# A change to a kernel

A Trainium2 kernel in raw Bass. Each change is traced through the code before it is run; then its result is given, and at the end why.

## The inputs

From the reference program:

~~~python
D_MODEL = 1024
BATCH = 1
SEQ = 512
DEPTH = 2
MLA_HEADS = 8
MLA_Q_LORA = 256
MLA_KV_LORA = 128
MLA_NOPE = 64
MLA_ROPE = 32
MLA_V = 64
MLA_WIDTH = MLA_HEADS * MLA_V
DIFF_HEADS = 4
DIFF_HEAD_DIM = 64
DIFF_WIDTH = DIFF_HEADS * 2 * DIFF_HEAD_DIM
DIFF_ROT = DIFF_HEAD_DIM // 4
ROPE_THETA = 500000.0
Q_BLOCK = 128
DEEPNORM_ALPHA = (2 * DEPTH) ** 0.25
DEEPNORM_BETA = (8 * DEPTH) ** -0.25
LN_EPS = 1e-5
RMS_EPS = 1e-6
IN_SPLITS = (MLA_Q_LORA, MLA_KV_LORA, MLA_ROPE, MLA_WIDTH,
             DIFF_WIDTH, DIFF_WIDTH, DIFF_WIDTH, DIFF_WIDTH, 2 * D_MODEL)
IN_COLS = sum(IN_SPLITS)
SSM_WIDTH = 512
SSM_GROUP = 16
SSM_GROUPS = SSM_WIDTH // SSM_GROUP
SSM_STATE = 64
LOG_DT_MIN = math.log(1e-3)
LOG_DT_MAX = math.log(1e-1)
ATTN_HEADS = 8
HEAD_DIM = 64
ATTN_WIDTH = ATTN_HEADS * HEAD_DIM
D_FF = 2816
FFN_RES = 0.5
N_SUB = 3
IN_WIDTH = SSM_WIDTH + 3 * ATTN_WIDTH + ATTN_HEADS + 2 * D_MODEL
_drawn_inputs = setup_inputs
def setup_inputs(seed=0):
    out = dict(first_inputs(seed))
    for name, value in second_inputs(seed + 1).items():
        if name != "x":
            out[name + "_2"] = value
    return out
def setup_inputs(seed=0):
    import zlib
    import numpy as np
    out = dict(_drawn_inputs(seed))
    spreads = {}
    factors = {'g_q': 8.0,
     'w_q_up': 3.417,
     'g_kv': 8.0,
     'w_kv_up': 3.075,
     'diff_lambda': 2.829,
     'g_diff': 8.0,
     'w_branch_a': 3.06,
     'b_merge': 8.0,
     'mod_b_2': 2.9,
     'norm_pre_2': 4.306,
     'norm_post_2': 5.621,
     'ssm_a_re_2': 200.0,
     'ssm_a_im_2': 65.64,
     'ssm_log_dt_2': 80.832,
     'ssm_b_re_2': 118.52,
     'ssm_b_im_2': 114.736,
     'ssm_c_re_2': 126.632,
     'ssm_c_im_2': 125.856}
    for name, (base, spread) in spreads.items():
        noise = np.random.default_rng([zlib.crc32(name.encode()), seed]).standard_normal(out[name].shape)
        drawn = base * np.exp(spread * noise) if base else spread * noise
        out[name] = __import__('jax').numpy.asarray(drawn.astype(out[name].dtype))
    for name, factor in factors.items():
        out[name] = (out[name] * factor).astype(out[name].dtype)
    return out
~~~

## The kernel

This version passes the check below. Parts that the changes do not touch are left out, as marked.

~~~python
import math
import numpy as np
import concourse.bass as bass
from concourse import mybir
from contextlib import ExitStack
F32 = mybir.dt.float32
F32R = mybir.dt.float32r
ALU = mybir.AluOpType
ACT = mybir.ActivationFunctionType
AX = mybir.AxisListType
P = 128
D = 1024
T = 512
DEPTH = 2
KT = D // P
TT = T // P
# ... lines 17 to 35 left out
SW, SG, SN, SP_ = 512, 16, 16, 64
NG = SW // SG
# ... lines 38 to 45 left out
CH = 8
NC = T // CH
# ... lines 48 to 85 left out
        own.hi_done, own.lo_done, own.used = sem("w_hi_done"), sem("w_lo_done"), sem("w_used")
# ... lines 87 to 90 left out
        self.ring = ring.signals(self.sem)
# ... lines 92 to 114 left out
    nc.tensor.matmul(out, wl, xh, start=start, stop=False)
    nc.tensor.matmul(out, wh, xl, start=False, stop=False)
    return nc.tensor.matmul(out, wh, xh, start=False, stop=stop)
# ... lines 118 to 120 left out
def values(nc, pe, ring, b0, xh, xl, out, after=None):
# ... lines 122 to 142 left out
        last = nc.tensor.matmul(out[r, 0:P], weight, x[:, g * P:(g + 1) * P], start=start, stop=stop)
# ... lines 144 to 147 left out
        last = nc.tensor.matmul(out[:, g * P:(g + 1) * P], one_row, r, start=True, stop=True)
# ... lines 149 to 151 left out
        last = nc.tensor.matmul(out[:, t * P:(t + 1) * P], r[:, t:t + 1].broadcast_to([P, P]), ident, start=True, stop=True)
    return last
def first_block(nc, block, mem, consts, own, prev, after, bank, xT, xh, xl, l, w_in, g_q, w_q_up, g_kv, w_kv_up,
# ... lines 155 to 157 left out
    ring, evac, s_x, sem = own.ring, own.evac, own.x_ready, own.sem
# ... lines 159 to 179 left out
    SG = mem("SG", [P, 2 * TT, T], F32)
# ... lines 181 to 232 left out
    B_QD, B_KD, B_UP, B_VD, B_GA, B_GB, B_F = 4, 8, 12, 16, 20, 24, 28
    B_T = B_F + 3 * NG1
    B_BB = B_T + 3
    B_OUT = B_BB + NG1 + 1 + 4 * (KT - NG1 - 1)
# ... lines 237 to 269 left out
    before = [max((d for d in range(i) if slot_of[d] is not None and slot_of[d] == slot_of[i]), default=-1) for i in range(NCH)]
    load_at, at = [], 0
    for i in range(NCH):
# ... lines 273 to 276 left out
        at = max(at, first if before[i] < 0 else chunk_at[before[i]] + 9)
# ... lines 278 to 286 left out
    used, turn = [0] * 8, {}
# ... lines 288 to 361 left out
    own.used, own.end, own.spreads, own.s_spread = used, B_END, 2 + HD, s_spread
# ... lines 363 to 365 left out
    def free(pe, label):
        b, k = turn[label]
        if k:
            pe.wait_ge(evac[b], k)
        elif prev is not None:
            pe.wait_ge(prev.evac[b], prev.used[b])
        return bank[b]
    def held(label):
        return bank[turn[label][0]]
    def read(ins, label):
        return ins.then_inc(evac[turn[label][0]], 1)
    def wait_read(eng, label):
        b, k = turn[label]
        eng.wait_ge(evac[b], k + 1)
# ... lines 380 to 388 left out
    def _(sp):
# ... lines 390 to 428 left out
        if prev is None:
            sp.dma_start(tables[:, :], big[:, :]).then_inc(s_tab, 16)
            for i in range(4):
                part = slice(i * 256, i * 256 + 256)
# ... lines 433 to 472 left out
    def _(pe):
        def weights(n, s):
            pe.wait_ge(ring.lo_done, n + 1)
            return ring.hi[s], ring.lo[s]
        def product(out, n, s, kt, x, x_lo, wait=None, m=P):
            wh, wl = weights(n, s)
            for k in range(kt):
                if wait is not None:
                    pe.wait_ge(wait, k + 1)
                c = slice(k * P, k * P + m)
                last = mm3(nc, out, wh[:, c], wl[:, c], x[:, k, :], x_lo[:, k, :], k == 0, k == kt - 1)
# ... lines 484 to 494 left out
        for k in range(KT):
            pe.wait_ge(s_x, k + 1)
            for s in range(3):
                wh, wl = weights(s, s)
                c = slice(k * P, (k + 1) * P)
                last = mm3(nc, banks[s], wh[:, c], wl[:, c], xh[:, k, :], xl[:, k, :], k == 0, k == KT - 1)
                if k == KT - 1:
                    last.then_inc(ring.used, 1)
        product(free(pe, ("lat", 3)), 3, 3, KT, xh, xl).then_inc(ring.used, 1)
# ... lines 504 to 516 left out
        def swap(i, src, rot, rows=slice(0, P)):
            out = free(pe, ("r", i))
            nc.tensor.matmul(out[rows, :], rot[rows, rows], src, start=True, stop=True).then_inc(s_rotated, 1)
        for s in range(4):
            n = B_QD + s
            product(free(pe, ("qd", s)), n, s, KT, xh, xl).then_inc(ring.used, 1)
# ... lines 523 to 534 left out
        for s in range(4):
            n = B_KD + s
            product(free(pe, ("kd", s)), n, s, KT, xh, xl).then_inc(ring.used, 1)
            wait_read(pe, ("qd", s))
            swap(s, QD[:, s, :], rot_d)
        for b in range(2):
            wh, wl = weights(B_UP + b, b)
            pe.wait_ge(s_cn, 2)
            for h in range(4 * b, 4 * b + 4):
                out = free(pe, ("qh", h))
                for k in range(2):
                    c = slice(k * 384 + (h % 4) * QK, k * 384 + (h % 4) * QK + QK)
                    last = mm3(nc, out[0:QK, :], wh[:, c], wl[:, c], cnh[:, k, :], cnl[:, k, :], k == 0, k == 1)
            last.then_inc(ring.used, 1)
            for s in range(4):
# ... lines 550 to 552 left out
                else:
                    wait_read(pe, ("qh", s))
                    swap(8 + s, QT[NOPE:QK, s, :], rot_a, slice(NOPE, QK))
        wh, wl = weights(B_UP + 2, 2)
        pe.wait_ge(s_cn, 3)
        for h in range(HA):
            if h >= 4:
                wait_read(pe, ("qh", h))
                swap(8 + h, QT[NOPE:QK, h, :], rot_a, slice(NOPE, QK))
            c = slice(h * NOPE, (h + 1) * NOPE)
            last = mm3(nc, free(pe, ("kh", h))[0:NOPE, :], wh[:, c], wl[:, c], cnh[:, 2, :], cnl[:, 2, :], True, True)
            last.then_inc(s_up if h < HA - 1 else ring.used, 1)
        wh, wl = weights(B_UP + 3, 3)
        for t in range(TT):
            c = slice(t * P, (t + 1) * P)
            out = free(pe, ("va", t))
            nc.tensor.matmul(out[:, :], cnh[:, 2, c], wl[:, 0:AW], start=True, stop=False)
            nc.tensor.matmul(out[:, :], cnl[:, 2, c], wh[:, 0:AW], start=False, stop=False)
            last = nc.tensor.matmul(out[:, :], cnh[:, 2, c], wh[:, 0:AW], start=False, stop=True)
# ... lines 572 to 575 left out
        values(nc, pe, ring, B_VD, xh, xl, lambda t: free(pe, ("vd", t)), lambda b: mod_turns(B_VD + b))
        def fill(n):
            kind, m = filler(n)
            x, x_lo, kt = {"ba": (YAh, YAl, 4), "bb": (YBh, YBl, 4)}.get(kind, (xh, xl, KT))
# ... lines 580 to 601 left out
        def attend_a(i, keys):
# ... lines 603 to 608 left out
            c = slice(q * P, (q + 1) * P)
            for k in keys:
                for side in range(2):
                    h, r = 2 * p + side, slice(side * VH, side * VH + VH)
# ... lines 613 to 627 left out
        def scores_d(j):
# ... lines 629 to 631 left out
            for m in range(2):
                r = slice(m * DH, (m + 1) * DH)
# ... lines 634 to 683 left out
        for k, s in [(k, s) for k in range(KT - 2) for s in range(4)] + [(k, s) for s in range(4) for k in (KT - 2, KT - 1)]:
            if s == 0:
                pe.wait_ge(s_m, k + 1)
            for s in (s,):
                wh, wl = weights(B_OUT + s, (B_OUT + s) % 4) if k == 0 else (ring.hi[(B_OUT + s) % 4], ring.lo[(B_OUT + s) % 4])
                cc = slice(k * P, (k + 1) * P)
                last = mm3(nc, banks[s], wh[:, cc], wl[:, cc], MH[k][:, :], ML[k][:, :], k == 0, k == KT - 1)
# ... lines 691 to 710 left out
        for m in range(4, KT):
            n = B_OUT + m
            wh, wl = weights(n, n % 4)
            out = free(pe, ("out", m))
            for k in range(KT):
                if m == 4 and k == 2:
                    nc.tensor.matmul(free(pe, "near"), ones[:, 1, :], xT[:, 0, :], start=True, stop=True).then_inc(s_stat, 1)
                cc = slice(k * P, (k + 1) * P)
                last = mm3(nc, out, wh[:, cc], wl[:, cc], MH[k][:, :], ML[k][:, :], k == 0, k == KT - 1)
# ... lines 720 to 728 left out
    def _(act):
# ... lines 730 to 734 left out
        if prev is None:
            for i in range(KT):
                act.wait_ge(s_xturn, i + 1)
                nc.scalar.activation(xh[:, i, :], held(("in", i)), ACT.Copy).then_inc(s_xhi, 1)
# ... lines 739 to 781 left out
        for s in range(4):
            act.wait_ge(ring.used, B_GA + s + 1)
            nc.scalar.activation(SG[:, s, :], held(("ga", s))[:, :], ACT.Tanh, scale=0.5).then_inc(s_th, 1)
# ... lines 785 to 817 left out
        def gate(n):
            kind, m = filler(n)
            act.wait_ge(ring.used, n + 1)
            if kind == "gb":
                nc.scalar.activation(SG[:, 4 + m, :], held((kind, m))[:, :], ACT.Tanh, scale=0.5).then_inc(s_th, 1)
# ... lines 823 to 868 left out
        for m in range(KT):
            act.wait_ge(s_norm, m + 1)
            nc.scalar.activation(xT[:, m, :], xT[:, m, :], ACT.Identity, bias=vcol[:, V_LB + m:V_LB + m + 1]).then_inc(s_final, 1)
            if after is not None:
                act.wait_ge(s_final, m + 1)
                nc.scalar.activation(xh[:, m, :], xT[:, m, :], ACT.Copy).then_inc(s_high, 1)
# ... lines 875 to 877 left out
    def _(dve):
        step = Count(s_dve)
        V = nc.vector
        if prev is None:
            for i in range(KT):
                dve.wait_ge(s_xhi, i + 1)
                V.tensor_tensor(xl[:, i, :], held(("in", i)), xh[:, i, :].bitcast(F32), ALU.subtract).then_inc(s_x, 1)
# ... lines 885 to 919 left out
        rope, every = slice(NOPE, QK), slice(0, P)
# ... lines 921 to 945 left out
        def chunk(i):
# ... lines 947 to 949 left out
            for k in range(2):
                w = mraw[slot][:, k * 512:(k + 1) * 512]
                cc = cs[:, 2 * (i % 4) + k:2 * (i % 4) + k + 1]
                if i % 4 == k == 0:
                    ins = V.tensor_scalar(macc[:, :], w, cc, None, ALU.mult)
                else:
                    ins = V.scalar_tensor_tensor(macc[:, :], w, cc, macc[:, :], ALU.mult, ALU.add)
# ... lines 957 to 968 left out
        def half_chunk(h):
            i, k = FIRST_CH + h // 2, h % 2
            w, cc = mhalf[h % 3][:, :], cs[:, 2 * (i % 4) + k:2 * (i % 4) + k + 1]
            dve.wait_ge(s_hload[h % 3], 16 * (h // 3) + 16)
            if i % 4 == k == 0:
                if i > FIRST_CH:
                    dve.wait_ge(s_mturn, i // 4)
                ins = V.tensor_scalar(macc_c[:, :], w, cc, None, ALU.mult)
            else:
                dve.wait_ge(s_hused, h)
                ins = V.scalar_tensor_tensor(macc_c[:, :], w, cc, macc_c[:, :], ALU.mult, ALU.add)
            ins.then_inc(s_hused, 1)
        def gated(i):
            label = ("ga", i) if i < 4 else ("gb", i - 4)
            dve.wait_ge(s_th, i + 1)
            read(V.scalar_tensor_tensor(SG[:, i, :], SG[:, i, :], 1.0, held(label)[:, :], ALU.add, ALU.mult), label)
        for n in range(B_VD, B_GB):
            chunks(n)
            if n >= B_GA:
                gated(n - B_GA)
# ... lines 989 to 991 left out
        def gate_pair(p):
            dve.wait_ge(s_att, 2 * p + 2)
            read(V.scalar_tensor_tensor(SG[:, p, :], held(("o", p))[:, :], 0.5, SG[:, p, :],
# ... lines 995 to 1024 left out
        def finish_head(h):
# ... lines 1026 to 1030 left out
            step.done(dve, V.tensor_tensor(OD[:, h, :], OD[:, h, :], SG[:, 4 + h, :], ALU.mult))
            split_dve(nc, dve, step, YBh[:, h, :], YBl[:, h, :], OD[:, h, :]).then_inc(s_yb, 1)
        def taken(n):
            kind, m = filler(n)
            if kind == "gb":
                gated(4 + m)
# ... lines 1037 to 1057 left out
        for t in range(4):
            wait_read(dve, ("o", t))
            split_dve(nc, dve, step, YAh[:, t, :], YAl[:, t, :], SG[:, t, :]).then_inc(s_ya, 1)
# ... lines 1061 to 1155 left out
        def low_next(m):
            if after is not None:
                dve.wait_ge(s_high, m + 1)
                V.tensor_tensor(xl[:, m, :], xT[:, m, :], xh[:, m, :].bitcast(F32), ALU.subtract).then_inc(after.x_ready, 1)
# ... lines 1160 to 1176 left out
def second_block(nc, mem, consts, ring, bank, xT, xh, xl, l, mod_b, norm_pre,
                 norm_post, ffn_w_in, ffn_w_out, mix_w_in, forget_b, a_re, a_im, log_dt, b_re, b_im,
                 c_re, c_im, ssm_d, glu_w, attn_w_out, mix_w_out, mod_cols):
    ident, mask, ones, eps, u_dram, y_dram, g_dram = consts
# ... lines 1181 to 1185 left out
    GP = NG // 2
# ... lines 1187 to 1195 left out
    pcol = mem("pcol", [P, 3, GP], F32)
    ldt = mem("ldt", [P, 2], F32)
    Br, Bi = mem("Br", [P, GP, SG], F32), mem("Bi", [P, GP, SG], F32)
# ... lines 1199 to 1207 left out
    dmat = mem("dmat", [P, CH, SG], F32, over="ones")
    Bbr, Bbi = mem("Bbr", [P, GP + 1, SG], F32), mem("Bbi", [P, GP + 1, SG], F32)
    ident_r, mask_r = mem("ident_r", [P, P], F32R, over="vrow2"), mem("mask_r", [P, P], F32R, over="prow")
    pick = mem("pick", [P, HF], F32R)
    big = mem.at
    HH = mem("HH", [P, FT, T], F32R)
    HL = mem("HL", [P, FT, T], F32R)
    y = mem("y", [P, KT, T], F32, over="xh")
    ysq = [mem(f"ysq{i}", [P, T], F32, over="xl", skip=4 * T * i) for i in range(2)]
    ycr = [mem(f"ycr{i}", [P, T], F32, over="xl", skip=4 * T * (2 + i)) for i in range(2)]
    tot = {x: mem(f"tot_{x}", [P, T], F32, over="xl", skip=4 * T * (4 + i)) for i, x in enumerate(("sq", "ysq", "ycr"))}
    mem.at = big
# ... lines 1220 to 1222 left out
    Cr, Ci = mem("Cr", [P, GP, 9, SG], F32), mem("Ci", [P, GP, 9, SG], F32)
    Kn = mem("Kn", [P, CH, P], F32)
    Btr, Bti = mem("Btr", [P, GP, P], F32), mem("Bti", [P, GP, P], F32)
    Mt = mem("Mt", [P, NG, P], F32)
    us = mem("us", [P, 4, CH, NC], F32)
    PWr, PWi = mem("PWr", [P, CH, GP], F32), mem("PWi", [P, CH, GP], F32)
# ... lines 1229 to 1233 left out
    small = {x: mem(x, [P, GP], mybir.dt.int32 if x == "ki" else F32, **home(x)) for x in places}
    small.update((x, mem(x, [P, GP], F32)) for x in ("rho", "u_r", "u_i", "v_r", "v_i"))
    ki = small["ki"]
    PW0r, PW0i = (mem(x, [P, CH, GP], F32, over="rstd", skip=1024 + 512 * i) for i, x in enumerate(("PW0r", "PW0i")))
    b1, b2 = (mem(x, [P, GP, SG], F32, over="acc2", skip=1024 * i) for i, x in enumerate(("b1", "b2")))
    mem.at = big
    fwide = mem("fwide", [P, KT, P], F32, over="VT")
    fwh, fwl = mem("fwh", [P, KT, P], F32R, over="Kn"), mem("fwl", [P, KT, P], F32R, over="VT", skip=4 * KT * P)
    half = 4 * GP * NC
    T1r, T1i = mem("T1r", [P, GP, P], F32, over="Mt"), mem("T1i", [P, GP, P], F32, over="Mt", skip=4 * GP * P)
    ct = [mem(f"ct{i}", [P, GP, CH, SG], F32, over=x) for i, x in enumerate(("Btr", "Bti"))]
    ccol = mem("ccol", [P, 2, GP, SG], F32, over="Mt")
    crow = mem("crow", [P, 2, 4, 2, SP_], F32, over="Mt", skip=4096)
    z1, z2 = (mem(x, [P, GP, NC // 2], F32, over="Mt", skip=8192 + i * half // 2) for i, x in enumerate(("z1", "z2")))
    tt_ = [mem(f"tt{i}", [P, GP, P], F32, over="Btr", skip=i * 4 * GP * P) for i in range(2)]
    U = mem("U", [P, NG, NC], F32, over="us")
    Er, Ei = (mem(x, [P, GP, NC], F32, over="th0", skip=i * half) for i, x in enumerate(("Er", "Ei")))
    sa, sb = (mem(x, [P, GP // 2, NC], F32, over="Btr", skip=half + i * half // 2) for i, x in enumerate(("sa", "sb")))
    Zr, Zi, Xr = (mem(x, [P, GP, NC], F32, over="Btr", skip=i * half) for i, x in ((0, "Zr"), (2, "Zi"), (3, "Xr")))
    Yc = mem("Yc", [P, NG, NC], F32, over="Kn")
    gt = mem("gt", [P, 4, T], F32, over="Kn")
    ych = mem("ych", [P, 4, CH, NC], F32, over="Bti")
    zh, zl = mem("zh", [P, 4, T], F32R, over="Bti"), mem("zl", [P, 4, T], F32R, over="Kn")
    gtv = gt[:, :, :].rearrange("p t (c s) -> p t s c", s=CH)
# ... lines 1258 to 1265 left out
    nmax, rsum, rinv = (mem(x, [P, 32], F32, over="PWr", skip=128 * i) for i, x in enumerate(("nm2", "rs2", "ri2")))
    ring = ring.signals(sem)
    evac = [sem(f"evacuated{b}") for b in range(8)]
    names = ("vectors_in", "vectors_turned", "vectors_ready", "c_ready", "modulation", "h_split",
             "square", "square_taken", "y_scaled", "y_square", "y_cross", "sums_taken", "mean_ready", "root_ready", "root_spread",
# ... lines 1271 to 1277 stand in the diff
    s = {x: sem(x) for x in names}
    used, turn = [0] * 8, {}
    def hold(label, b):
        turn[label] = (b, used[b])
        used[b] += 1
# ... lines 1283 to 1302 left out
    NF = 2 * KT
    NFA = 10
    parts = [(f, range(a, b)) for i in range(0, NF - NFA, 3) for f, cuts in
# ... lines 1306 to 1310 left out
    for i in range(8):
        hold(("bt", i), 4 + i % 4)
    for i in range(2):
        hold(("xr", i), 4 + i)
        hold(("xi", i), 6 + i)
    for f in range(2, NFA):
# ... lines 1317 to 1332 stand in the diff
    for m in range(KT):
        for i, x in enumerate(("zv", "zg", "ab")):
            hold((x, m), 3 * (m % 2) + i)
    for m in range(KT):
        hold(("mo", m), m % 4)
    for label, b in (("sq1", 7), ("ysq1", 6), ("ycr1", 5), ("post1", 4), ("pre2", 7)):
# ... lines 1339 to 1351 left out
    def free(pe, label):
        b, k = turn[label]
        if k:
            pe.wait_ge(evac[b], k)
        return bank[b]
    def held(label):
        return bank[turn[label][0]]
    def read(ins, label):
        return ins.then_inc(evac[turn[label][0]], 1)
    def wait_read(eng, label):
        b, k = turn[label]
        eng.wait_ge(evac[b], k + 1)
# ... lines 1364 to 1370 left out
    B_U = B_OF[0] + 32
    B_K, B_Q, B_V, B_G = B_U + 4, B_U + 8, B_U + 12, B_U + 16
    B_MG = B_G + NF
# ... lines 1374 to 1389 left out
    def _(sp):
        def parameters():
            sp.dma_start(prow[0:GP, :], a_re[bass.ds(l, 1)].rearrange("a (g h) p -> (a g) (h p)", h=2)).then_inc(s["params_in"], 16)
            sp.dma_start(prow[GP:2 * GP, :], a_im[bass.ds(l, 1)].rearrange("a (g h) p -> (a g) (h p)", h=2)).then_inc(s["params_in"], 16)
            sp.dma_start(ldt[2 * GP:3 * GP, :], log_dt[bass.ds(l, 1)].rearrange("a (g h) -> (a g) h", h=2)).then_inc(s["params_in"], 16)
# ... lines 1395 to 1398 left out
            for a in range(4):
                own = ssm_d[bass.ds(l, 1)].rearrange("a (q j h m) -> a q j h m", q=2, j=CH, h=2)[:, a % 2, :, a // 2, :]
                sp.dma_start(dmat[32 * a:32 * a + SG, :, :], own.broadcast_to([SG, CH, SG])).then_inc(s["params_in"], 16)
        def ffn(sub):
            def hidden(i):
                for b in range(4):
                    col = i * (2 * P) + (b // 2 * P + b % 2 * FF)
                    cols = bass.ds(col, P) if not isinstance(i, int) else slice(col, col + P)
# ... lines 1407 to 1418 left out
        def gate(f):
            column(B_G + f, (M_GA, M_GB)[f % 2], KT - 1 - f // 2)
# ... lines 1421 to 1428 left out
        def merge_block(i):
            if i % 2 == 0:
                glu_block(i // 2)
            else:
                fetch(sp, ring, B_MG + i, (B_MG + i) % 4, awo[:, :, i // 2 * P:(i // 2 + 1) * P])
# ... lines 1434 to 1449 left out
        uv = u_dram.rearrange("(g n) (s c) -> n s g c", n=SG, s=CH)
        for t in range(CH):
            sp.dma_start(U[t * SG:(t + 1) * SG, :, :], uv[:, t, :, :]).then_inc(s["u_in"], 16)
        def taps(*steps):
            for t in steps:
                for a in range(4):
                    to = Mt[t * SG:(t + 1) * SG, :, 0:(CH - t) * SG].rearrange("p (q j h) c -> p q j h c", q=2, h=2)[:, a % 2, :, a // 2, :]
                    sp.dma_start(to, Kn[32 * a:32 * a + SG, :, t * SG:P]).then_inc(s["m_in"], 16)
        for f in range(10):
            gate(f)
        sp.wait_ge(s["m_cleared"], 1)
        sp.wait_ge(s["skip_added"], 4)
        for i in range(4):
            taps(2 * i, 2 * i + 1)
# ... lines 1464 to 1478 stand in the diff
        for m in range(2, KT):
            if m > 2:
                for i in range(2 * m + 4, 2 * m + 6):
                    if i < 2 * KT:
                        merge_block(i)
                    else:
# ... lines 1485 to 1494 left out
    def _(pool):
# ... lines 1496 to 1501 left out
        quads(4, B_G + 4)
        for b in range(2):
            split_lo(nc, pool, ring, B_G + 4 + b, b, BLK)
        pool.wait_ge(s["b_turned"], 8)
        nc.gpsimd.memset(Mt[:, :, :].rearrange("p g c -> p (g c)"), 0.0).then_inc(s["m_cleared"], 1)
        for b in range(2, 4):
            split_lo(nc, pool, ring, B_G + 4 + b, b, BLK)
        quads(B_G + 8, B_END)
    @block.tensor
    def _(pe):
        def weights(n, b):
            pe.wait_ge(ring.lo_done, n + 1)
            return ring.hi[b], ring.lo[b]
        def product(out, n, b, kt, x, x_lo, wait=None, off=0, k0=0, total=None, at=0):
            wh, wl = weights(n, b)
            total = total or kt
            for k in range(kt):
                if wait is not None:
                    pe.wait_ge(wait, at + k0 + k + 1)
                cc = slice(off + k * P, off + k * P + P)
                last = mm3(nc, out, wh[:, cc], wl[:, cc], x[:, k0 + k, :], x_lo[:, k0 + k, :],
                           k0 + k == 0, k0 + k == total - 1)
            return last
        def products(labels, n0, x, x_lo, at, banks=None):
            banks = banks or [free(pe, label) for label in labels]
            order = [(k, b) for k in range(KT - 2) for b in range(4)] + [(k, b) for b in range(4) for k in (KT - 2, KT - 1)]
            for k, b in order:
                if b == 0:
                    pe.wait_ge(s["h_split"], at + k + 1)
                wh, wl = weights(n0 + b, b) if k == 0 else (ring.hi[b], ring.lo[b])
                cc = slice(k * P, k * P + P)
                last = mm3(nc, banks[b], wh[:, cc], wl[:, cc], x[:, k, :], x_lo[:, k, :], k == 0, k == KT - 1)
                if k == KT - 1:
                    last.then_inc(ring.used, 1)
        def sums(out, x, start, stop):
            for g in range(TT):
                r = slice(32 * g, 32 * g + 32)
# ... lines 1539 to 1583 left out
        def ffn(sub):
            if sub == 0:
                entry_norm()
            def hidden(i):
                for b in range(4):
                    pe.wait_ge(evac[b], i + turn[f"in{sub}"][b])
                    n = i * 4 + (B_IN[sub] + b)
                    product(bank[b], n, b, KT, xh, xl).then_inc(ring.used, 1)
# ... lines 1592 to 1594 left out
            products(None, B_IN[sub], xh, xl, 16 * sub, bank[0:4])
            with nc.tensor.Fori(1, FT // 2) as i:
                hidden(i)
            for m in range(KT):
                pe.wait_ge(evac[m % 2], m // 2 + turn[f"out{sub}"][m % 2])
                for b in range(4):
                    n = 4 * m + (B_OF[sub] + b)
                    if sub == m == 0 and b == 2:
                        pe.wait_ge(s["dt_spread"], 1)
                        out = free(pe, "prow")
                        nc.tensor.transpose(out[:, 0:3 * GP], prow[0:3 * GP, :], ident[0:3 * GP, 0:3 * GP]).then_inc(s["vectors_turned"], 1)
# ... lines 1606 to 1610 left out
        products([("u", t) for t in range(4)], B_U, xh, xl, 8)
# ... lines 1612 to 1617 left out
        for q, b0 in (("k", B_K), ("q", B_Q)):
            for t in range(4):
                product(free(pe, (q, t)), b0 + t, t, KT, xh, xl).then_inc(ring.used, 1)
        pe.wait_ge(s["f_split"], 1)
        out = free(pe, "f")
        for k in range(KT):
            last = mm3(nc, out, fwh[:, k, :], fwl[:, k, :], xh[:, k, :], xl[:, k, :], k == 0, k == KT - 1)
        last.then_inc(s["f_logits"], 1)
        values(nc, pe, ring, B_V, xh, xl, lambda t: free(pe, ("v", t)))
        def gate(f, ks=range(KT)):
            out = free(pe, ("g", f)) if 0 in ks else held(("g", f))
            wh, wl = weights(B_G + f, f % 4)
            for k in ks:
                cc = slice(k * P, k * P + P)
                last = mm3(nc, out, wh[:, cc], wl[:, cc], xh[:, k, :], xl[:, k, :], k == 0, k == KT - 1)
            if KT - 1 in ks:
                last.then_inc(ring.used, 1)
        def gate_parts(g):
            f, ks = parts[g]
            gate(f, ks)
# ... lines 1638 to 1640 left out
        for i in range(2):
            out = free(pe, ("kt", i))
            for j in range(4 * i, 4 * i + 4):
                o = out[:, j % 4 * P:(j % 4 + 1) * P]
                for a in (0, 2, 1, 3):
                    gp, h = a % 2 * 8 + j, a // 2
                    r, to = slice(h * SP_, h * SP_ + SP_), slice(32 * a, 32 * a + 32)
# ... lines 1648 to 1664 left out
        for part, label in ((Btr, "xr"), (Bti, "xi")):
            for i in range(2):
                out = free(pe, (label, i))
                for g8 in range(8):
                    gp = 8 * i + g8
                    for h in range(2):
                        r = slice(h * SP_, (h + 1) * SP_)
                        last = nc.tensor.matmul(out[r, g8 * NC:(g8 + 1) * NC], part[:, gp, r], U[:, 2 * gp + h, :], start=True, stop=True)
# ... lines 1673 to 1680 left out
        def scores(g):
            p, q = divmod(g, TT)
            n = (q + 1) * P
            out = [free(pe, ("s", 2 * g + side))[:, 0:n] for side in range(2)]
            for side in range(2):
                r = slice(side * 64, side * 64 + 64)
                nc.tensor.matmul(out[side], QT[r, p, q * P:n], KTr[r, p, 0:n], start=True, stop=False)
            for side in range(2):
                h, r = 2 * p + side, slice(side * 64, side * 64 + H2)
# ... lines 1690 to 1708 stand in the diff
            out = free(pe, ("t", j))
            for k in range(q + 1):
                last = nc.tensor.transpose(out[:, k * P:(k + 1) * P], PX[j % 4][:, k * P:(k + 1) * P], ident[:, :])
            last.then_inc(s["turned"], 1)
        def attend(g):
            p, q = divmod(g, TT)
            out = free(pe, ("o", p)) if q == 0 else held(("o", p))
            c = slice(q * P, (q + 1) * P)
            for side in range(2):
                wait_read(pe, ("t", 2 * g + side))
            for k in range(q + 1):
                for side in range(2):
                    h, r = 2 * p + side, slice(side * 64, side * 64 + 64)
                    ins = nc.tensor.matmul(out[r, c], VT[:, k, h * 64:(h + 1) * 64], PTr[side][:, k, :],
                                           start=k == 0, stop=k == q)
                    if k == q == TT - 1:
                        ins.then_inc(s["attended"], 1)
        scores(0)
        scores(1)
# ... lines 1728 to 1741 stand in the diff
            if m == 0:
                pe.wait_ge(s["z_split"], 4)
            product(free(pe, ("zg", m)), n, n % 4, 4, zh, zl, off=512)
            product(free(pe, ("zv", m)), n, n % 4, 4, zh, zl).then_inc(ring.used, 1)
            if m == 0:
                wait_read(pe, ("o", HF // 2 - 1))
# ... lines 1748 to 1755 left out
    def _(act):
# ... lines 1757 to 1787 left out
        def shift(i, k):
# ... lines 1789 to 1792 left out
            nc.scalar.activation(xh[:, k, :], th[k % 2][:, :], ACT.Identity, bias=modc[:, i, 0, k:k + 1]).then_inc(s["h_high"], 1)
# ... lines 1794 to 1848 left out
        for t in range(4):
            act.wait_ge(ring.used, B_U + t + 1)
            read(nc.scalar.activation(us[:, t, :, :], held(("u", t)).rearrange("p (c s) -> p s c", s=CH), ACT.Copy), ("u", t))
# ... lines 1852 to 1865 left out
        for t in range(3):
            hi(B_G + t)
        for t in range(4):
            act.wait_ge(ring.used, B_V + 4)
            read(nc.scalar.activation(VT[:, t, :], held(("v", t)), ACT.Copy), ("v", t))
            if t == 0:
                hi(B_G + 3)
        def gate(f):
            act.wait_ge(ring.used, B_G + f + 1)
# ... lines 1875 to 1881 left out
            hi(B_G + 4 + f)
# ... lines 1883 to 1894 left out
            read(nc.scalar.activation(dst[:, i % 4 * 4:i % 4 * 4 + 4, :].rearrange("p g c -> p (g c)"), held(("bt", i)), ACT.Copy), ("bt", i))
        for f in range(2, NFA - 1):
            gate(f)
        def take_chunk(i):
            act.wait_ge(s["chunk_out"], i + 1)
            read(nc.scalar.activation(Yc[:, 16 * (i // 2):16 * (i // 2) + 16, :].rearrange("p (g h) c -> p h g c", h=2)[:, i % 2], held(("y", i)).rearrange("p (g c) -> p g c", g=8), ACT.Copy), ("y", i))
# ... lines 1901 to 1907 stand in the diff
                nc.scalar.activation(gt[:, t - 1, :], gt[:, t - 1, :], ACT.Tanh, scale=math.sqrt(2 / math.pi)).then_inc(s["gelu_tanh"], 1)
        def exps(j):
            n = (place(j)[1] + 1) * P
            if j >= 4:
                act.wait_ge(s["turned"], j - 3)
            act.wait_ge(s["maxima"], j + 1)
# ... lines 1914 to 1918 left out
        act.wait_ge(s["states"], 4)
# ... lines 1920 to 1922 left out
        for j in range(NI):
            p, q, side, h = place(j)
            if side == q == 0 and p:
                keep_pair(p - 1)
            act.wait_ge(s["turned"], j + 1)
            read(nc.scalar.activation(PTr[side][:, 0:q + 1, :],
                                      held(("t", j))[:, 0:(q + 1) * P].rearrange("p (k t) -> p k t", t=P), ACT.Copy), ("t", j))
            if side:
                g = j // 2
# ... lines 1932 to 1939 stand in the diff
            gelu(j)
        keep_pair(HF // 2 - 1)
        for m in range(KT):
            n = B_MG + 2 * m
            act.wait_ge(ring.used, n + 1)
            if m >= 2:
# ... lines 1946 to 1961 left out
    def _(dve):
        step = Count(s["dve_step"])
        V, S = nc.vector, small
# ... lines 1965 to 2006 left out
        def entry_norm():
# ... lines 2008 to 2011 left out
            at = {}
# ... lines 2013 to 2023 left out
        def low(i, k):
            dve.wait_ge(s["h_high"], 8 * i + k + 1)
            V.scalar_tensor_tensor(xl[:, k, :], th[k % 2][:, :], modc[:, i, 0, k:k + 1], xh[:, k, :].bitcast(F32), ADD, SUB).then_inc(s["h_split"], 1)
        def exit_norm(i):
# ... lines 2028 to 2043 left out
            at = {}
            def part(k):
# ... lines 2046 to 2048 left out
                else:
                    step.mark(ins)
                    at[k] = step.n
            def added(k):
                if k == KT - 1:
                    wait_read(dve, label)
                else:
                    dve.wait_ge(step.sem, at[k])
                V.tensor_tensor(xT[:, k, :], xT[:, k, :], y[:, k, :], ADD).then_inc(s["y_sum"], 1)
            def scaled(k):
                dve.wait_ge(s["y_sum"], 8 * i + k + 1)
# ... lines 2060 to 2064 left out
            if i == 2:
# ... lines 2066 to 2069 left out
                dve.wait_ge(s["y_sum"], 8 * i + KT)
# ... lines 2071 to 2087 left out
        def prepare(m):
            if m == 0:
                dve.wait_ge(s["vectors_turned"], 2)
                read(V.tensor_copy(pcol[:, :, :].rearrange("p i g -> p (i g)"), held("prow")[:, 0:3 * GP]), "prow")
# ... lines 2092 to 2142 left out
            if m == 4:
                step.done(dve, V.memset(Bbr[:, GP, :], 0.0))
                step.done(dve, V.memset(Bbi[:, GP, :], 0.0))
                t1, t2 = b1[:, :, :], b2[:, :, :]
                fr, fi = (f[x][:, :, None].broadcast_to([P, GP, SG]) for x in ("fr", "fi"))
                cmul(Bbr[:, 0:GP, :], Bbi[:, 0:GP, :], fr, fi, Br[:, :, :], Bi[:, :, :], t1, t2)
# ... lines 2149 to 2153 left out
        def ffn(sub):
# ... lines 2155 to 2175 left out
            if sub == 0:
                dve.wait_ge(s["params_in"], 16 * 10)
                V.tensor_copy(prow[2 * GP:3 * GP, :].rearrange("g (h p) -> g h p", h=2),
                              ldt[2 * GP:3 * GP, :, None].broadcast_to([GP, 2, SP_])).then_inc(s["dt_spread"], 1)
                for a in range(4):
                    q = slice(32 * a, 32 * a + SG)
                    step.mark(V.tensor_tensor(dmat[q, :, :], dmat[q, :, :], ident[q, None, q].broadcast_to([SG, CH, SG]), MUL))
# ... lines 2183 to 2209 left out
        while k < NC:
            br, bi = (f[x][:, :, None].broadcast_to([P, GP, k]) for x in (a, b))
            cmul(Er[:, :, k:2 * k], Ei[:, :, k:2 * k], Er[:, :, 0:k], Ei[:, :, 0:k], br, bi, z1[:, :, 0:k], z2[:, :, 0:k])
            k *= 2
            if k < NC:
                cmul(f[c2], f[d2], f[a], f[b], f[a], f[b], f["w1"], f["w2"])
                a, b, c2, d2 = c2, d2, a, b
        for i, label in enumerate(("crow_r", "crow_i")):
            dve.wait_ge(s["c_turned"], i + 1)
            for h in range(2):
                r = slice(h * SP_, (h + 1) * SP_)
                src = held(label)[r, :].rearrange("p (q h m) -> p q h m", h=2, m=SG)[:, :, h, :]
# ... lines 2222 to 2227 left out
        full = [P, GP, CH, SG]
# ... lines 2229 to 2231 left out
        step.done(dve, V.tensor_copy(Cr[:, :, CH, :], ccol[:, 0, :, :]))
        ts(Ci[:, :, CH, :], ccol[:, 1, :, :], -1.0, MUL)
        tt(ta, pr, cr, MUL)
        tt(tb, pi, ci, MUL)
        V.tensor_tensor(Cr[:, :, 0:CH, :], ta, tb, SUB).then_inc(s["c_powers"], 1)
# ... lines 2237 to 2239 left out
        flat = [x.rearrange("p g j m -> p g (j m)") for x in (Ci[:, :, 0:CH, :], ta, tb)]
        V.scalar_tensor_tensor(flat[0], flat[1], -1.0, flat[2], MUL, SUB).then_inc(s["c_powers"], 1)
        dve.wait_ge(s["c_powers"], 2)
        full = [P, GP, CH - 1, SG]
        pr, pi = (w.rearrange("p j g -> p g j")[:, :, :, None].broadcast_to(full) for w in (PWr[:, 1:CH, :], PWi[:, 1:CH, :]))
        br, bi = (w[:, 0:GP, None, :].broadcast_to(full) for w in (Bbr, Bbi))
        ta, tb, outr, outi = (x.rearrange("p g (s n) -> p g s n", s=CH)[:, :, 0:CH - 1, :] for x in (tt_[0][:, :, :], tt_[1][:, :, :], T1r[:, :, :], T1i[:, :, :]))
        step.done(dve, V.tensor_copy(T1r[:, :, P - SG:P], Bbr[:, 0:GP, :]))
        step.done(dve, V.tensor_copy(T1i[:, :, P - SG:P], Bbi[:, 0:GP, :]))
# ... lines 2249 to 2262 left out
        for r in (slice(32, H2), slice(96, 64 + H2)):
# ... lines 2264 to 2267 left out
        for a in range(4):
            own = Kn[32 * a:32 * a + SG, :, P - SG:P]
            V.tensor_tensor(own, own, dmat[32 * a:32 * a + SG, :, :], ADD).then_inc(s["skip_added"], 1)
        dve.wait_ge(s["injected"], 4)
        step.done(dve, V.tensor_copy(Xr[:, :, :], f["rho"][:, :, None].broadcast_to([P, GP, NC])))
# ... lines 2273 to 2275 left out
        for i in range(2):
            g = slice(8 * i, 8 * i + 8)
            xr, xi = (held((x, i)).rearrange("p (g c) -> p g c", g=8)[:, :, 0:NC - 1] for x in ("xr", "xi"))
            er, ei = Er[:, g, 1:NC], Ei[:, g, 1:NC]
            a, b = sa[:, :, 1:NC], sb[:, :, 1:NC]
            tt(a, xr, er, MUL)
            tt(b, xi, ei, MUL)
            tt(Zr[:, g, 1:NC], a, b, ADD)
# ... lines 2284 to 2287 left out
            tt(Zi[:, g, 1:NC], a, b, SUB)
# ... lines 2289 to 2291 left out
        for i in range(2):
            g = slice(8 * i, 8 * i + 8)
# ... lines 2294 to 2297 left out
            V.tensor_tensor(Xr[:, g, :], t1, t2, SUB).then_inc(s["states"], 1)
            dve.wait_ge(s["states"], 2 * i + 1)
            tt(t1, zr, ei, MUL)
            tt(t2, zi, er, MUL)
            V.tensor_tensor(zi, t1, t2, ADD).then_inc(s["states"], 1)
            dve.wait_ge(s["states"], 2 * i + 2)
        def gelu(j):
            t, what = divmod(j - 21, 2)
            if what == 0 and 0 <= t < 4:
                dve.wait_ge(s["gelu_square"], t + 1)
                ts(gt[:, t, :], gt[:, t, :], 0.044715, MUL, 1.0, ADD)
                V.tensor_tensor(gtv[:, t, :, :], gtv[:, t, :, :], ych[:, t, :, :], MUL).then_inc(s["gelu_arg"], 1)
            t -= 1
            if what == 0 and 0 <= t < 4:
                dve.wait_ge(s["gelu_tanh"], t + 1)
                stt(gtv[:, t, :, :], gtv[:, t, :, :], 1.0, ych[:, t, :, :], ADD, MUL)
# ... lines 2314 to 2330 left out
        for g in range(NS):
# ... lines 2332 to 2365 left out
    first, last = min(x.num for x in sems), max(x.num for x in sems)
# ... lines 2367 to 2370 left out
class Memory:
    def __init__(self, nc, base, end):
        self.nc, self.at, self.end, self.place, self.tag = nc, base, end, {}, ""
    def __call__(self, name, shape, dtype, over=None, skip=0):
# ... lines 2375 to 2378 left out
        if over is None:
            at = self.at
            self.at += size
            assert self.at <= self.end, (name, self.at - self.end)
        else:
            at = self.place[over] + skip
        self.place[name] = at
        return self.nc.alloc_sbuf_tensor_at(name + self.tag, shape, dtype, offset=at)
def program(nc, out, arg):
# ... lines 2388 to 2392 left out
    with ctx:
# ... lines 2394 to 2402 left out
        ring = Ring(*([mem(f"w_{kind}{s}", [P, BLK], dtype) for s in range(RING)]
                      for kind, dtype in (("raw", F32), ("hi", F32R), ("lo", F32R))))
        mod_cols = mem("mod_cols", [P, DEPTH, MODC // P], F32)
        xT = mem("xT", [P, KT, T], F32)
        xh = mem("xh", [P, KT, T], F32R)
        xl = mem("xl", [P, KT, T], F32R)
        u_dram, y_dram = (nc.dram_tensor(x, (SW, T), F32, kind="Internal").ap() for x in ("u_scratch", "y_scratch"))
        g_dram = nc.dram_tensor("g_scratch", (12, P, T), F32, kind="Internal").ap()
        start = mem.at
        def turn_out():
            rows = mem("rows_out", [P, TT, D], F32)
            mem.at = start
# ... lines 2415 to 2438 left out
        for l in range(DEPTH):
            mem.at, mem.tag = start, f"_l{l}"
            first_block(nc, block, mem, (ident, rot_a, rot_d, rope_dram, ones, eps), own[l], own[l - 1] if l else None,
                        own[l + 1] if l + 1 < DEPTH else None, bank, xT, xh, xl, l, *(arg[x] for x in FIRST), lam_dram,
# ... lines 2443 to 2450 left out
        mem.at = start
        if SECOND:
            with nc.Fori(0, DEPTH) as l:
                second_block(nc, mem, (ident, mask, ones, eps, u_dram, y_dram, g_dram), ring, bank, xT, xh, xl, l,
                             *(arg[x] for x in SECOND), mod_cols)
            mem.at = start
# ... lines 2457 to 2477 left out
~~~

## The check

Each version is built for the chip and then run in the instruction-level simulator with its race detector on. The run must end, and the outputs must be finite and agree with the reference within bounds. A version can fail by a data race, a semaphore race, a deadlock, NaN or inf, wrong values, a read of memory that it has not written, or a refusal by the build. The simulator fills memory that was never written with NaN and refuses most reads of bytes that still belong to an earlier tile.

## Change 1, to the kernel above

~~~diff
--- before.py
+++ after.py
@@ -1271,7 +1271,7 @@
              "tanh", "hidden", "params_in", "dt_spread",
              "tanh_r", "tanh_x", "sines", "r_ready", "x_ready", "angle_ready", "c_rows", "c_turned", "c_cols",
              "b_powers", "b_turned", "c_powers", "k_taps", "m_cleared", "m_in", "u_out", "u_in", "injected",
-             "states", "chunk_out", "gate_out0", "gate_out1", "gate_in0", "gate_in1", "y_out", "y_in", "y_sum", "gelu_square", "gelu_arg", "gelu_tanh",
+             "states", "chunk_out", "gate_out0", "gate_out1", "gate_in0", "gate_in1", "y_out0", "y_out1", "y_in0", "y_in1", "y_sum", "gelu_square", "gelu_arg", "gelu_tanh",
              "skip_added", "z_split", "f_split", "f_logits", "f_biased", "f_exp", "f_log", "cum_ready", "scores", "maxima",
              "probs", "turned", "attended", "o_high", "merged", "dve_step", "tables", "pre_std", "post_ready",
              "scaled", "new_mean", "h_high", "y_added")
@@ -1317,16 +1317,16 @@
         hold(("g", f), f % 4 if f < NFA - 2 else f - NFA + 8)
     NI = HF * TT
     NS = NI // 2
-    YS = 2
+    YN = 8
     for f in range(NFA, NF):
         hold(("g", f), 7)
-    for j in range(2 * YS + 8):
+    for j in range(2 * YN):
         hold(("t", j), 4)
     for i in range(4):
         hold(("y", i), 5)
     for j in range(NI):
         hold(("s", j), j % 4)
-        if j >= 2 * YS + 8:
+        if j >= 2 * YN:
             hold(("t", j), 4 + j % 2)
     for p in range(HF // 2):
         hold(("o", p), 6)
@@ -1464,15 +1464,24 @@
             gate(10 + i)
         for f in (14, 15):
             gate(f)
+        yv = y_dram.rearrange("(g m) (t c) -> m t g c", m=SG, t=CH)
+        def y_half(i):
+            wait_read(sp, ("y", 2 * i + 1))
+            g = slice(i * GP, (i + 1) * GP)
+            for t in range(CH):
+                sp.dma_start(yv[:, CH - 1 - t, g, :], Yc[t * SG:(t + 1) * SG, g, :]).then_inc(s[f"y_out{i}"], 16)
+        def y_back(i):
+            sp.wait_ge(s[f"y_out{i}"], 16 * 8)
+            sp.dma_start(ych[:, 2 * i:2 * i + 2, :, :].rearrange("p t s c -> p t (s c)"),
+                         y_dram.rearrange("(t p) c -> p t c", p=P)[:, 2 * i:2 * i + 2, :]).then_inc(s[f"y_in{i}"], 16)
         for i in range(3):
             merge_block(i)
-        wait_read(sp, ("y", 3))
-        yv = y_dram.rearrange("(g m) (t c) -> m t g c", m=SG, t=CH)
-        for t in range(CH):
-            sp.dma_start(yv[:, CH - 1 - t, :, :], Yc[t * SG:(t + 1) * SG, :, :]).then_inc(s["y_out"], 16)
-        sp.wait_ge(s["y_out"], 16 * 8)
-        sp.dma_start(ych[:, :, :, :].rearrange("p t s c -> p t (s c)"), y_dram.rearrange("(t p) c -> p t c", p=P)).then_inc(s["y_in"], 16)
-        for i in range(3, 10):
+        y_half(0)
+        merge_block(3)
+        y_half(1)
+        y_back(0)
+        y_back(1)
+        for i in range(4, 10):
             merge_block(i)
         for f in (10, 11):
             sp.wait_ge(*kept(f))
@@ -1690,19 +1699,35 @@
                 nc.tensor.matmul(out[side], pick[r, h:h + 1].broadcast_to([H2, P]), cum_hl[r, 0:n], start=False, stop=False)
             for side in range(2):
                 nc.tensor.matmul(out[side][:, q * P:n], ident_r[:, :], mask_r[:, :], start=False, stop=True).then_inc(s["scores"], 1)
-        def y_product(i):
-            if i == 0:
+        def y_and_gate(step):
+            f, ks = parts[step]
+            i, at = step // 2, step % 2 * 4
+            if step == 0:
                 pe.wait_ge(s["m_in"], 16 * 32)
                 pe.wait_ge(s["states"], 4)
-            out = free(pe, ("y", i))
-            for g8 in range(8):
-                g = 16 * (i // 2) + 2 * g8 + i % 2
+            out = free(pe, ("y", i)) if at == 0 else held(("y", i))
+            gated = free(pe, ("g", f)) if 0 in ks else held(("g", f))
+            wh, wl = weights(B_G + f, f % 4)
+            for n in range(4):
+                g = 16 * (i // 2) + 2 * (at + n) + i % 2
                 r = slice(g % 2 * SP_, g % 2 * SP_ + SP_)
-                o = out[:, g8 * NC:(g8 + 1) * NC]
+                o = out[:, (at + n) * NC:(at + n + 1) * NC]
+                dense = n < len(ks)
+                if dense:
+                    k = ks[n]
+                    cc = slice(k * P, k * P + P)
+                    nc.tensor.matmul(gated, wl[:, cc], xh[:, k, :], start=k == 0, stop=False)
                 nc.tensor.matmul(o, Mt[:, g, :], U[:, g, :], start=True, stop=False)
+                if dense:
+                    nc.tensor.matmul(gated, wh[:, cc], xl[:, k, :], start=False, stop=False)
                 nc.tensor.matmul(o, Cr[r, g // 2, 0:8, :].rearrange("p j m -> p (j m)"), Xr[r, g // 2, :], start=False, stop=False)
+                if dense:
+                    last = nc.tensor.matmul(gated, wh[:, cc], xh[:, k, :], start=False, stop=k == KT - 1)
+                    if k == KT - 1:
+                        last.then_inc(ring.used, 1)
                 last = nc.tensor.matmul(o, Ci[r, g // 2, 0:8, :].rearrange("p j m -> p (j m)"), Zi[r, g // 2, :], start=False, stop=True)
-            last.then_inc(s["chunk_out"], 1)
+            if at:
+                last.then_inc(s["chunk_out"], 1)
         def turn_probs(j):
             q = place(j)[1]
             pe.wait_ge(s["probs"], j + 1)
@@ -1728,14 +1753,15 @@
         gate(NFA - 1)
         for g in range(NS):
             turn_probs(2 * g)
-            if g < YS + 4:
+            if g < YN:
                 scores(g + 2)
             turn_probs(2 * g + 1)
-            if YS + 4 <= g < NS - 2:
+            if YN <= g < NS - 2:
                 scores(g + 2)
-            if YS <= g < YS + 4:
-                y_product(g - YS)
-            gate_parts(g)
+            if g < YN:
+                y_and_gate(g)
+            else:
+                gate_parts(g)
             attend(g)
         for m in range(KT):
             n = B_MG + 2 * m
@@ -1901,7 +1927,7 @@
         def gelu(j):
             t, what = divmod(j - 20, 2)
             if what == 0 and 0 <= t < 4:
-                act.wait_ge(s["y_in"], 16)
+                act.wait_ge(s[f"y_in{t // 2}"], 16)
                 nc.scalar.activation(gtv[:, t, :, :], ych[:, t, :, :], ACT.Square).then_inc(s["gelu_square"], 1)
             if what == 0 and 0 <= t - 1 < 4:
                 act.wait_ge(s["gelu_arg"], t)
@@ -1932,8 +1958,8 @@
                 for i in (2 * g + 4, 2 * g + 5):
                     if i < NI:
                         exps(i)
-                if YS <= g < YS + 4:
-                    take_chunk(g - YS)
+                if g < YN and g % 2:
+                    take_chunk(g // 2)
                 f, ks = parts[g]
                 if KT - 1 in ks:
                     gate(f)
~~~

### Trace

1. The hunks in order.
 - Names: `y_out`/`y_in` become `y_out0/1` and `y_in0/1`, two more semaphores.
 - Holds: `YS=2` becomes `YN=8`. `("t", j)` sits on bank 4 for j<16 (was j<12) and alternates 4/5 from j=16. `("y", i)` stays on bank 5.
 - SP: the Yc store is split by group half (`y_half`) and the ych load by tile half (`y_back`). `merge_block(3)` moves between the two stores.
 - PE: `y_product` becomes `y_and_gate(step)`, half a y bank interleaved with one gate part.
 - PE loop: y runs at g=0..7 (was 2..5), and `scores(g+2)` is early for g=6,7 too.
 - ACT: the square waits on `y_in{t // 2}`, and `take_chunk(g // 2)` runs at odd g<8.

2. Work in `y_and_gate`. Step 0 gives i=0, at=0; step 1 gives i=0, at=4; step 5 gives i=2, at=4; step 7 gives i=3, at=4. The group is `16*(i//2)+2*(at+n)+i%2`. The old g8 ran 0..7 and at+n covers 0..3 then 4..7, so every (i, g8) occurs once. The output slice `(at+n)*NC` matches. `chunk_out` rises only when at=4, four times in all, and `take_chunk(i)` waits for i+1 at g=2i+1. The counts agree.

3. Does the gate part lose a k? The body serves at most four, by `dense = n < len(ks)`. The cuts are left out. The printed frame takes gates in threes (`range(0, NF - NFA, 3)`), and `parts[g]` is indexed for 16 steps. Six gates of eight k make 48 k over 16 parts, an average of three. Pieces of 3,3,2 / 3,3,2 / 4,4 would fit, but a piece longer than four cannot be excluded from the page. Nothing printed shows one.

4. Arithmetic order of a gate k: `wl*xh` with start at k==0, then `wh*xl`, then `wh*xh` with stop at k==7. That is `mm3`. `ring.used` is incremented on the last of these, before `last` is reassigned to the Ci matmul. The ring count per gate is unchanged.

5. Do interleaved groups spoil has_written? The Trainium skill's PSUM page says a first matmul clears bits over its own 2 KiB bank in the quadrants written. Gate parts use bank 7 and y uses bank 5. Inside bank 5, group n+1's start comes after group n's stop, so only finished sums lose bits. Bank 7 stays open across steps while others write banks 0 to 6: scores 0-3, t on 4, y on 5, o on 6. The open sum is safe.

6. Bank order. The bank 5 holds are y0..y3, then t17, t19 and so on. PE reaches t17 at g=8, and its `free` waits for y3's read, made by ACT at g=7. y1 starts at step 2 and waits for y0's read, made by ACT at g=1. Bank 4 takes t0..t15 in order, then t16. Hold order equals use order everywhere.

7. Could PE and ACT block each other? For g, PE issues t(2g), scores(g+2), t(2g+1), y and gate, attend. ACT reads t(2g) and t(2g+1), runs exps 2g+4 and 2g+5, takes a chunk at odd g, then evacuates the gate. At g=6, scores(8) needs s12 and s13 released. Their exps were issued at g=4 and need `turned` only up to 10. ACT's take at g=1 needs PE step 1, which needs nothing from ACT at g=1 beyond the t and s reads ahead of it. The maxima code on DVE is left out, but receiving scores(8) and (9) earlier takes nothing from it. No cycle appears.

8. The m_in wait now comes at g=0. SP issues taps(6,7) after gate(12), whose raw slot 0 holds f=8. Its hi split needs f=4 used, and the gates through f=9 precede the loop. `skip_added` and the states come before DVE's g loop in program order. So 512 is reached without any progress inside the loop.

9. SP order at `merge_block(3)`. It fetches into slot 3, last held by f=15, whose split needs f=11 used. No input of gate 11 depends on y storage, so gate 11 finishes inside the attention loop. Under the cuts supposed in step 3 that is g=5. y_half(1) and both y_back then follow, ahead of gelu at j=20 (g=10). A later gate 11 would stall, but it still waits on nothing SP withholds: gates 14 and 15 and merges 0 to 2 are already queued.

10. Bytes of Yc. Kn is 4096 bytes and Yc is 8192 over Kn, so it runs 4096 into Btr, which is Zr. take_chunk(0) writes over Kn, which the taps DMAs read. PE waited m_in 512 before `chunk_out`, and ACT waits on `chunk_out`. The second half lies on Zr, whose readers on DVE end before states reaches 4, which PE awaited.

11. Does ych land on live states? ych is over Bti: Zi occupies bytes 0..4095 and Xr 4096..8191. `y_back(0)` would overwrite Zi, which PE reads until step 7. SP issues it after `y_half(1)`, which opens with `wait_read(sp, ("y", 3))`. That read follows `chunk_out` 4, hence the last Ci matmul. This order holds for both halves.

12. gt over Kn: tiles 0,1 are bytes 0..4095, Yc groups 0..15; tiles 2,3 are groups 16..31. The square of tile t waits `y_in{t//2}`, which SP issued after `y_out{t//2}` reached 128. So the store has finished reading exactly the half being overwritten. zh and zl follow tile by tile and inherit that order. ACT writes Yc groups 16..31 while store 0 reads groups 0..15, disjoint bytes.

13. DRAM: groups 0..15 are rows 0..255, equal to tiles 0 and 1 of "(t p) c". Load 0 reads only what store 0 wrote, and store 1 writes rows 256..511. The Trainium skill's DMA page says two DMAs in flight sharing a semaphore leave intermediate counts meaningless. Each wait here is for the full 8x16, so that warning is met. Shapes are [16,16,64] on both sides, with partitions in dim 0.

14. Does a longer y phase meet another writer of Mt, U, Cr or Xr at g=6,7? Gate destinations and the PX/PTr placement are left out. gate(10) and keep_pair(0) already ran before the last old chunk; under step 3's cuts gate(12) comes after take_chunk(3) at g=7. gate(11) at g=5 is newly ahead of it. `kept(10)` and `kept(11)` are treated alike on SP, but their bytes are not printed.

15. Weighing: counts, banks, byte halves and DRAM rows all close. The riskiest access is the ych load over Zi and Xr, closed by `wait_read(sp, ("y", 3))` ahead of both loads. What remains is the hidden cuts, hidden placements and the room for two more semaphores. The forecast is that the version will pass.

Verdict before the run: it passes the check (chance of passing: 83 in 100).

### Result

The version passed the check. It also gave the right result on a Trainium2 chip.

## Why change 1 passed

A near version failed with a data race:

~~~text
RaceCondition: Single-core race (core 0)
WRITE(ych_10842) without proper synchronization with prior op READ(Zi_10838) which is PE instruction #6761, but this WRITE is only synchronized with PE instructions through #6739. The current op is SDMA packets on HWDGE queue of SP (qSPDynamicHW) engines 0,1,2,3,4,5,6,7,8,9,10,11,12,13,14,15 (#497 on engine 0).
Prior Instruction I-13717 :  PE Matmult out=[dt.float32@bank5_set:[[512, 128], [1, 64]]] in=[dt.float32@Zi_10838_set+512:[[1024, 64], [1, 64]], dt.float32@Ci_10778_set+1152:[[2304, 64], [1, 128]]] start_tensor_calc=False stop_tensor_calc=True tile_size=(64, 128) tile_position=(0, 0) 
[cut]
~~~

From that version to this one:

~~~diff
--- before.py
+++ after.py
@@ -1272,5 +1272,5 @@
              "tanh_r", "tanh_x", "sines", "r_ready", "x_ready", "angle_ready", "c_rows", "c_turned", "c_cols",
              "b_powers", "b_turned", "c_powers", "k_taps", "m_cleared", "m_in", "u_out", "u_in", "injected",
-             "states", "chunk_out", "gate_out0", "gate_out1", "gate_in0", "gate_in1", "y_out", "y_in", "y_sum", "gelu_square", "gelu_arg", "gelu_tanh",
+             "states", "chunk_out", "gate_out0", "gate_out1", "gate_in0", "gate_in1", "y_out0", "y_out1", "y_in0", "y_in1", "y_sum", "gelu_square", "gelu_arg", "gelu_tanh",
              "skip_added", "z_split", "f_split", "f_logits", "f_biased", "f_exp", "f_log", "cum_ready", "scores", "maxima",
              "probs", "turned", "attended", "o_high", "merged", "dve_step", "tables", "pre_std", "post_ready",
@@ -1470,8 +1470,9 @@
             g = slice(i * GP, (i + 1) * GP)
             for t in range(CH):
-                sp.dma_start(yv[:, CH - 1 - t, g, :], Yc[t * SG:(t + 1) * SG, g, :]).then_inc(s["y_out"], 16)
-            sp.wait_ge(s["y_out"], 16 * 8 * (i + 1))
+                sp.dma_start(yv[:, CH - 1 - t, g, :], Yc[t * SG:(t + 1) * SG, g, :]).then_inc(s[f"y_out{i}"], 16)
+        def y_back(i):
+            sp.wait_ge(s[f"y_out{i}"], 16 * 8)
             sp.dma_start(ych[:, 2 * i:2 * i + 2, :, :].rearrange("p t s c -> p t (s c)"),
-                         y_dram.rearrange("(t p) c -> p t c", p=P)[:, 2 * i:2 * i + 2, :]).then_inc(s["y_in"], 16)
+                         y_dram.rearrange("(t p) c -> p t c", p=P)[:, 2 * i:2 * i + 2, :]).then_inc(s[f"y_in{i}"], 16)
         for i in range(3):
             merge_block(i)
@@ -1479,4 +1480,6 @@
         merge_block(3)
         y_half(1)
+        y_back(0)
+        y_back(1)
         for i in range(4, 10):
             merge_block(i)
@@ -1925,5 +1928,5 @@
             t, what = divmod(j - 20, 2)
             if what == 0 and 0 <= t < 4:
-                act.wait_ge(s["y_in"], 16 * (t // 2 + 1))
+                act.wait_ge(s[f"y_in{t // 2}"], 16)
                 nc.scalar.activation(gtv[:, t, :, :], ych[:, t, :, :], ACT.Square).then_inc(s["gelu_square"], 1)
             if what == 0 and 0 <= t - 1 < 4:
~~~

The easiest break is the early return load. `ych` lies over `Bti`; with `half` = 4096, `Zi` is its first 4096 bytes and `Xr` the next 4096. `y_back(0)` therefore writes exactly `Zi`, which PE reads until the last `Ci` matmul of step 7. `y_back(0)` stands after `y_half(1)`, whose first line, `wait_read(sp, ("y", 2 * i + 1))`, waits for the read of y3. That read follows `chunk_out` 4, so every reader of `Zi` and `Xr` is done.

The near version kept the load inside `y_half`, so half 0 was loaded after only y1 had been read. Its message names that pair: the SP DMA's WRITE(ych) against a PE read of `Zi` at +512, with `Ci` at +1152, on bank 5. Those offsets are pair 8 (8*64 and 8*144), group 16, the first product of y2 at step 4. PE was ordered only through #6739, the read at #6761. Splitting the load out and calling it after `y_half(1)` adds the missing wait.

The split `y_out` semaphores let both stores be in flight, each with its own 128 count, as the Trainium skill's DMA page asks.

The trace in hindsight. Step 11 decided it: it placed `Zi` and `Xr` under `ych` and named `wait_read(sp, ("y", 3))` ahead of both loads, which is the order the near version lacked for half 0. Steps 12 and 13 close the `gt` over `Yc` overlap and the per-half counts of 128. Steps 3, 9 and 14 rested on the left-out cuts, and step 14 also on unprinted gate destinations; step 7 left the maxima code open. The pass settles these in the simulator: no gate k was dropped beyond the check's bounds, no cycle or reported race arose, and the added semaphores fitted. The version also gave the right result on the chip.

To carry over. When a store and reload are split into halves to start earlier, check which overlaid tile each half's destination covers, and that the load waits for that tile's last reader, not merely for its own half's producer.
